# A fourth off-ring buffer for the first expert team's weights, paid for by shrinking the DMA scratch and moving the GpSimd loads to the SP queue

A Trainium2 kernel in raw Bass, reviewed for correctness before it was run.

## The reference

~~~python
import math
import jax, jax.numpy as jnp
from jax import lax
import numpy as np
D_MODEL = 2048
BATCH = 1
SEQ = 256
DEPTH = 1
CHUNK = 64
Q_BLOCK = 128
MIX_WIDTH = D_MODEL
ATTN_WIDTH = MIX_WIDTH // 2
RET_WIDTH = MIX_WIDTH - ATTN_WIDTH
ATTN_HEADS = 8
HEAD_DIM = ATTN_WIDTH // ATTN_HEADS
KV_HEADS = 2
KV_WIDTH = KV_HEADS * HEAD_DIM
IDX_HEADS = 16
IDX_DIM = 64
TOPK_MAX = 256
RET_HEADS = 8
RET_DK = RET_WIDTH // RET_HEADS
RET_DV = RET_WIDTH // RET_HEADS
ROT_BASE = 10000.0
N_GROUPS = 4
EXPERTS_PER_GROUP = 8
N_EXPERTS = N_GROUPS * EXPERTS_PER_GROUP
TOP_EXPERTS = 2
EXPERT_FF = D_MODEL // 4
EPS = 1e-6
IN_SPLITS = (ATTN_WIDTH, KV_WIDTH, KV_WIDTH,
             IDX_HEADS * IDX_DIM, IDX_DIM, IDX_HEADS,
             RET_WIDTH, RET_WIDTH, RET_WIDTH, RET_WIDTH)
IN_WIDTH = sum(IN_SPLITS)
kernel_name = "hybrid_dsa_retention_hmoe"
def rms_norm(x, g):
    xf = x.astype(jnp.float32)
    y = xf * lax.rsqrt(jnp.mean(xf * xf, axis=-1, keepdims=True) + EPS)
    return (y * g.astype(jnp.float32)).astype(x.dtype)
def layer_norm(x, w, b):
    xf = x.astype(jnp.float32)
    mu = jnp.mean(xf, axis=-1, keepdims=True)
    var = jnp.mean(jnp.square(xf - mu), axis=-1, keepdims=True)
    y = (xf - mu) * lax.rsqrt(var + EPS)
    return (y * w.astype(jnp.float32) + b.astype(jnp.float32)).astype(x.dtype)
def split_columns(a, sizes):
    out, start = [], 0
    for s in sizes:
        out.append(a[..., start:start + s])
        start += s
    return out
def rotate(x, pos):
    half = x.shape[-1] // 2
    inv = 1.0 / (ROT_BASE ** jnp.linspace(0.0, 1.0, half, dtype=jnp.float32))
    ang = pos[:, None] * inv[None, :]
    c = jnp.cos(ang)[None, :, None, :]
    s = jnp.sin(ang)[None, :, None, :]
    x1, x2 = x[..., :half], x[..., half:]
    return jnp.concatenate([x1 * c - x2 * s, x1 * s + x2 * c], axis=-1)
def dsa_attention(q, k, v, qi, ki, wi):
    B, S = q.shape[0], q.shape[1]
    topk = min(TOPK_MAX, S // 4)
    nb = S // Q_BLOCK
    key_chunk = jnp.arange(S) // CHUNK
    ki32 = ki.astype(jnp.float32)
    def to_blocks(a):
        return a.reshape((B, nb, Q_BLOCK) + a.shape[2:]).swapaxes(0, 1)
    def block(args):
        qb, qib, wib, start = args
        q_chunk = (start + jnp.arange(Q_BLOCK)) // CHUNK
        visible = key_chunk[None, :] <= q_chunk[:, None]
        dots = jnp.einsum('bthd,bsd->bths', qib.astype(jnp.float32), ki32)
        score = jnp.einsum('bths,bth->bts', jax.nn.relu(dots), wib.astype(jnp.float32))
        score = jnp.where(visible[None], score, -jnp.inf)
        _, idx = lax.top_k(score, topk)
        valid = key_chunk[idx] <= q_chunk[None, :, None]
        ks = jax.vmap(lambda kb, ib: kb[ib])(k, idx)
        vs = jax.vmap(lambda vb, ib: vb[ib])(v, idx)
        qg = qb.reshape(B, Q_BLOCK, KV_HEADS, ATTN_HEADS // KV_HEADS, HEAD_DIM)
        s = jnp.einsum('btgrd,btkgd->btgrk', qg, ks).astype(jnp.float32) * (HEAD_DIM ** -0.5)
        s = jnp.where(valid[:, :, None, None, :], s, -jnp.inf)
        p = jax.nn.softmax(s, axis=-1).astype(v.dtype)
        o = jnp.einsum('btgrk,btkgd->btgrd', p, vs)
        return o.reshape(B, Q_BLOCK, ATTN_WIDTH)
    starts = jnp.arange(nb) * Q_BLOCK
    out = lax.map(block, (to_blocks(q), to_blocks(qi), to_blocks(wi), starts))
    return out.swapaxes(0, 1).reshape(B, S, ATTN_WIDTH)
def retention(q, k, v):
    B, S, H, dk = q.shape
    dv = v.shape[-1]
    nc = S // CHUNK
    log_gamma = jnp.log1p(-jnp.exp2(-5.0 - jnp.arange(H, dtype=jnp.float32)))
    n = jnp.arange(CHUNK, dtype=jnp.float32)
    rel = n[:, None] - n[None, :]
    intra = jnp.where(rel >= 0, jnp.exp(log_gamma[:, None, None] * jnp.maximum(rel, 0.0)), 0.0)
    cross_decay = jnp.exp(log_gamma[:, None] * (n + 1.0))[..., None]
    state_decay = jnp.exp(log_gamma[:, None] * (CHUNK - 1.0 - n))[..., None]
    chunk_decay = jnp.exp(log_gamma * CHUNK)[:, None, None]
    def to_chunks(a):
        return a.reshape(B, nc, CHUNK, H, a.shape[-1]).transpose(1, 0, 3, 2, 4)
    def step(R, inp):
        qc, kc, vc = inp
        inner = jnp.einsum('bhnd,bhmd->bhnm', qc, kc) * intra
        o = jnp.einsum('bhnm,bhme->bhne', inner, vc) + jnp.einsum('bhnd,bhde->bhne', qc, R) * cross_decay
        R = R * chunk_decay + jnp.einsum('bhmd,bhme->bhde', kc * state_decay, vc)
        return R, o
    R0 = jnp.zeros((B, H, dk, dv), jnp.float32)
    _, o = lax.scan(step, R0, (to_chunks(q), to_chunks(k), to_chunks(v)))
    return o.transpose(1, 0, 3, 2, 4).reshape(B, S, H, dv)
def hier_moe(h, w_group, w_router, w1, w3, w2):
    B, S, D = h.shape
    hf = h.reshape(B * S, D)
    h32 = hf.astype(jnp.float32)
    g_logits = h32 @ w_group.astype(jnp.float32)
    g_prob = jax.nn.softmax(g_logits, axis=-1)
    g_sel = jnp.argmax(g_logits, axis=-1)
    g_gate = jnp.take_along_axis(g_prob, g_sel[:, None], axis=-1)
    e_logits = jnp.einsum('nd,gde->nge', h32, w_router.astype(jnp.float32))
    e_logits = jnp.take_along_axis(e_logits, g_sel[:, None, None], axis=1)[:, 0]
    top_v, top_i = lax.top_k(e_logits, TOP_EXPERTS)
    top_w = jax.nn.softmax(top_v, axis=-1) * g_gate
    expert_id = g_sel[:, None] * EXPERTS_PER_GROUP + top_i
    comb = jnp.sum(jax.nn.one_hot(expert_id, N_EXPERTS, dtype=jnp.float32) * top_w[..., None], axis=1)
    a = jnp.einsum('nd,edf->nef', hf, w1)
    b = jnp.einsum('nd,edf->nef', hf, w3)
    y = jnp.einsum('nef,efd->nd', jax.nn.silu(a) * b * comb[..., None].astype(h.dtype), w2)
    return y.reshape(B, S, D)
def setup_inputs(seed: int = 0) -> dict:
    key = jax.random.key(seed)
    ks = jax.random.split(key, 16)
    f32 = jnp.float32
    def nrm(k, shape, fan_in):
        return jax.random.normal(k, shape, f32) * (fan_in ** -0.5)
    def gain(k, shape):
        return 1.0 + 0.01 * jax.random.normal(k, shape, f32)
    return {
        "x": jax.random.normal(ks[0], (BATCH, SEQ, D_MODEL), f32),
        "norm1_g": gain(ks[1], (DEPTH, D_MODEL)),
        "w_in": nrm(ks[2], (DEPTH, D_MODEL, IN_WIDTH), D_MODEL),
        "q_norm_g": gain(ks[3], (DEPTH, HEAD_DIM)),
        "k_norm_g": gain(ks[4], (DEPTH, HEAD_DIM)),
        "idx_k_ln_w": gain(ks[5], (DEPTH, IDX_DIM)),
        "idx_k_ln_b": 0.01 * jax.random.normal(ks[6], (DEPTH, IDX_DIM), f32),
        "ret_norm_g": gain(ks[7], (DEPTH, RET_WIDTH)),
        "w_out": nrm(ks[8], (DEPTH, MIX_WIDTH, D_MODEL), MIX_WIDTH),
        "norm2_g": gain(ks[9], (DEPTH, D_MODEL)),
        "w_group": nrm(ks[10], (DEPTH, D_MODEL, N_GROUPS), D_MODEL),
        "w_router": nrm(ks[11], (DEPTH, N_GROUPS, D_MODEL, EXPERTS_PER_GROUP), D_MODEL),
        "w1": nrm(ks[12], (DEPTH, N_EXPERTS, D_MODEL, EXPERT_FF), D_MODEL),
        "w3": nrm(ks[13], (DEPTH, N_EXPERTS, D_MODEL, EXPERT_FF), D_MODEL),
        "w2": nrm(ks[14], (DEPTH, N_EXPERTS, EXPERT_FF, D_MODEL), EXPERT_FF),
    }
def reference(x, norm1_g, w_in, q_norm_g, k_norm_g, idx_k_ln_w, idx_k_ln_b, ret_norm_g,
              w_out, norm2_g, w_group, w_router, w1, w3, w2):
    B, S, _ = x.shape
    pos = jnp.arange(S, dtype=jnp.float32)
    idx_w_scale = (IDX_HEADS ** -0.5) * (IDX_DIM ** -0.5)
    for l in range(DEPTH):
        h = rms_norm(x, norm1_g[l])
        proj = h @ w_in[l]
        aq, ak, av, iq, ik, iw, rq, rk, rv, rg = split_columns(proj, IN_SPLITS)
        aq = rms_norm(aq.reshape(B, S, ATTN_HEADS, HEAD_DIM), q_norm_g[l])
        ak = rms_norm(ak.reshape(B, S, KV_HEADS, HEAD_DIM), k_norm_g[l])
        av = av.reshape(B, S, KV_HEADS, HEAD_DIM)
        iq = iq.reshape(B, S, IDX_HEADS, IDX_DIM)
        ik = layer_norm(ik, idx_k_ln_w[l], idx_k_ln_b[l])
        iw = iw * idx_w_scale
        attn_out = dsa_attention(aq, ak, av, iq, ik, iw)
        rq = rotate(rq.reshape(B, S, RET_HEADS, RET_DK).astype(jnp.float32), pos)
        rk = rotate(rk.reshape(B, S, RET_HEADS, RET_DK).astype(jnp.float32), pos) * (RET_DK ** -0.5)
        rv = rv.reshape(B, S, RET_HEADS, RET_DV).astype(jnp.float32)
        ret = retention(rq, rk, rv)
        ret = rms_norm(ret, ret_norm_g[l].reshape(RET_HEADS, RET_DV)).reshape(B, S, RET_WIDTH)
        ret_out = (jax.nn.silu(rg.astype(jnp.float32)) * ret).astype(x.dtype)
        mixed = jnp.concatenate([attn_out.astype(x.dtype), ret_out], axis=-1) @ w_out[l]
        x = x + mixed
        x = x + hier_moe(rms_norm(x, norm2_g[l]), w_group[l], w_router[l], w1[l], w3[l], w2[l])
    return x
_drawn_inputs = setup_inputs
def setup_inputs(seed=0):
    import zlib
    import numpy as np
    out = dict(_drawn_inputs(seed))
    spreads = {}
    factors = {'q_norm_g': 5.297,
     'k_norm_g': 6.074,
     'idx_k_ln_b': 4.309,
     'ret_norm_g': 4.447,
     'norm2_g': 3.047}
    for name, (base, spread) in spreads.items():
        noise = np.random.default_rng([zlib.crc32(name.encode()), seed]).standard_normal(out[name].shape)
        drawn = base * np.exp(spread * noise) if base else spread * noise
        out[name] = __import__('jax').numpy.asarray(drawn.astype(out[name].dtype))
    for name, factor in factors.items():
        out[name] = (out[name] * factor).astype(out[name].dtype)
    return out
~~~

## The kernel before

This version passed the check below.

Parts that the change does not touch are left out, as marked.

~~~python
import math
from contextlib import ExitStack
import numpy as np
import concourse.bass as bass
from concourse import mybir
F32 = mybir.dt.float32
F32R = mybir.dt.float32r
I32 = mybir.dt.int32
U32 = mybir.dt.uint32
ALU = mybir.AluOpType
ACT = mybir.ActivationFunctionType
AX = mybir.AxisListType.X
P = 128
SEQ, D = 256, 2048
TH = SEQ // P
C = D // P
CHUNK = 64
HEADS, HD, KV = 8, 128, 2
IH, ID = 16, 64
TOPK = min(256, SEQ // 4)
GROUPS, PER_GROUP = 4, 8
EXPERTS, FF = 32, 512
J = FF // P
EPS = 1e-6
IN_WIDTH = 1024 + 256 + 256 + 1024 + 64 + 16 + 4 * 1024
AQ, AK, AV, IQ, IK, IW, RQ, RK, RV, RG = 0, 1024, 1280, 1536, 2560, 2624, 2640, 3664, 4688, 5712
NB = 512
IN_BLOCKS = ([(IQ, NB), (IQ + NB, 304), (IQ + NB + 304, 288)] + [(AQ, NB), (AQ + NB, NB), (AK, NB)]
             + [(RQ + i * NB, NB) for i in range(8)])
BLOCKS = len(IN_BLOCKS)
SLOTS = 32
TEAM = P // SLOTS
PAIRS = TEAM // 2
WIDE = FF // 2
TEAMS = EXPERTS // TEAM
PASSES = SEQ // SLOTS
SENT, HIDDEN, OFF = -3.0e38, -1.0e38, -1.0e30
BLOCK_UNITS = 8
UNITS_IN = BLOCK_UNITS * BLOCKS
OUT_BLOCKS = D // NB
OUT_ORDER = ([(nb, e) for half in range(2) for nb in range(2) for e in range(4 * half, 4 * half + 4)]
             + [(nb, e) for nb in range(2, OUT_BLOCKS) for e in range(BLOCK_UNITS)])
UNITS = UNITS_IN + len(OUT_ORDER)
FLAT_FREE = 65
OUT_DONE = [UNITS_IN + OUT_ORDER.index((nb, BLOCK_UNITS - 1)) + 1 for nb in range(OUT_BLOCKS)]
RAW = 4
SPLIT = 4
NARROW = UNITS - 8
X_PARTS = 4
X_COLS = D // X_PARTS
RING, EXTRA = 8, 3
UP_CHUNKS, DOWN_CHUNKS = 4 * TEAM, 2 * TEAM
TEAM_CHUNKS = UP_CHUNKS + DOWN_CHUNKS
LAST_GROUP = TEAM_CHUNKS - TEAM
LAST_PIECES = [(0, 2, 0, 2), (0, 1, 2, 2), (1, 1, 2, 2)]
STORES = [(0, 2), (2, 1), (3, 1)]
IDENT, BEFORE, ONES, COS, SIN, REL, IOTA = 0, 128, 256, 384, 512, 640, 896
GID = IOTA + SEQ + 8
CONSTS = GID + EXPERTS
SSQ, RSTD, QKS, QKR, MU, VAR, M8, NEG, SUM, RCP, RETS, RETR, EPS_AT, SSQ2, RSTD2, SLOT_RSTD = (
    0, 2, 4, 24, 44, 48, 52, 68, 84, 100, 116, 132, 148, 150, 158, 160)
LOG_GAMMA = [math.log1p(-2.0 ** (-5 - h)) for h in range(HEADS)]
def first_slot(k):
    return (k + EXTRA) % RING
def chunk_slot(k):
    return k % RING
def first_landed(k):
    return 16 * ((k - EXTRA) // RING + 1)
FIRST_FILLS = [1 + sum(k % RING == slot for k in range(RING + EXTRA, TEAM_CHUNKS)) for slot in range(RING)]
def fills(slot):
    return 3 if slot % 2 == 0 else 1
def chunk_landed(k):
    slot = chunk_slot(k)
    before = k // RING if slot % 2 == 0 else 0
    return 16 * (FIRST_FILLS[slot] - fills(slot) + before + 1)
def build(nc, x, norm1_g, w_in, q_norm_g, k_norm_g, idx_k_ln_w, idx_k_ln_b, ret_norm_g, w_out,
          norm2_g, w_group, w_router, w1, w3, w2, consts, out):
    ctx = ExitStack()
    with ctx:
        def sb(name, shape, dt=F32):
            return ctx.enter_context(nc.sbuf_tensor(name, shape, dt))
        def sem(name):
            return ctx.enter_context(nc.semaphore(name))
        base = (nc.sbuf_base + 31) // 32 * 32
        ring = sb("ring", [P, RING, 4096])
        def under_ring(name, at, n, dt=F32, parts=P):
            return nc.alloc_sbuf_tensor_at(name, [parts, n], dt, offset=base + 4 * at)
        FLAT = TH * IN_WIDTH
        flat = under_ring("flat", 0, FLAT)
        idx_buf = under_ring("idx_buf", FLAT, 2048)
        p_t0 = under_ring("p_t0", FLAT + 2048, 512)
        g_rows = under_ring("g_rows", FLAT + 2048, P, parts=C)
        raw_buf = under_ring("raw_buf", 4 * 4096, RAW * 2048)
        zT_half = [under_ring(f"zT_half{i}", (6 + i) * 4096, 4096, F32R) for i in range(2)]
        side = (nc.sbuf_base + 31) // 32 * 32
        side_buf = sb("side_buf", [P, 8192])
        w_split = nc.alloc_sbuf_tensor_at("w_split", [P, 8192], F32R, offset=side)
        W_HI, W_LO = (4096, 0), (6144, 2048)
        half_buf = sb("half_buf", [P, 2048])
        spare = [nc.alloc_sbuf_tensor_at(f"spare{i}", [P, 4096], F32, offset=side + 4 * 6144 * i) for i in range(2)]
        side_t = (nc.sbuf_base + 31) // 32 * 32
        p_t1 = sb("p_t1", [P, 512])
        gr_rows = nc.alloc_sbuf_tensor_at("gr_rows", [HEADS, P], F32, offset=side_t)
        route = nc.alloc_sbuf_tensor_at("route", [P, 512], F32, offset=side_t)
        xs = sb("xs", [P, TH, D])
        buf_a = sb("buf_a", [P, 4096])
        const = sb("const", [P, CONSTS])
        st = sb("st", [P, 162])
        flag = sb("flag", [P, 1], I32)
        idx8 = sb("idx8", [P, TH, 2, 8], U32)
        gr_col = sb("gr_col", [P, HEADS])
        g_col = sb("g_col", [P, C])
        g2_col = sb("g2_col", [P, C])
        g2_gate = sb("g2_gate", [P, C])
        ps = ctx.enter_context(nc.psum_tensor("ps", [P, 8, 512], F32))
        proj = flat[:, :].rearrange("p (t n) -> p t n", t=TH)
        ident = const[:, IDENT:IDENT + P]
        before = const[:, BEFORE:BEFORE + P]
        ones = const[:, ONES:ONES + P]
        iota32 = const[:, IOTA:IOTA + EXPERTS]
        iota1 = const[:, IOTA + 1:IOTA + 1 + SEQ]
        gid = const[:, GID:GID + EXPERTS]
        z = buf_a[:, :].rearrange("p (t n) -> p t n", t=TH)
        xs_flat = xs[:, :, :].rearrange("p t n -> p (t n)")
        extra = [xs_flat, spare[0], spare[1]]
        zT = half_buf[:, :].rearrange("p (b c t) -> p b c t", b=2, c=4)
        rot = buf_a[:, 0:2048].rearrange("p (a h d) -> p a h d", a=4, h=HEADS)
        sq = buf_a[:, 0:2 * 1280].rearrange("p (t n) -> p t n", t=TH)
        gain_q = buf_a[:, 3328:3456]
        gain_k = buf_a[:, 3456:3584]
        ln_w = buf_a[:, 3584:3648]
        ln_b = buf_a[:, 3648:3712]
        ik_dup = buf_a[:, 3712:3968].rearrange("p (t n) -> p t n", t=TH)
        prob = buf_a[:, 2048:4096].rearrange("p (b h s) -> p b h s", b=4, h=2)
        inner = buf_a[:, 0:3072].rearrange("p (b n) -> p b n", b=HEADS)
        decay = buf_a[:, 3072:4096].rearrange("p (b n) -> p b n", b=4)
        relu = half_buf[:, :].rearrange("p (b n) -> p b n", b=4)
        aqT = half_buf[:, :].rearrange("p (h t) -> p h t", h=HEADS)
        iqT = idx_buf[:, :].rearrange("p (h t) -> p h t", h=IH // 2)
        rkT, rqT = aqT, iqT
        p_t = [p_t0, p_t1]
        sq_r = half_buf[:, :].rearrange("p (t n) -> p t n", t=TH)
        akT = flat[:, IQ:IQ + 512].rearrange("p (h t) -> p h t", h=KV)
        bias = flat[:, IQ + 512:IQ + 1024].rearrange("p (t s) -> p t s", t=TH)
        ikT = p_t0[:, 0:256]
        score = p_t1[:, :].rearrange("p (t s) -> p t s", t=TH)
        def zhi(c, n=1):
            return zT_half[c // 8][:, c % 8 * SEQ:(c % 8 + n) * SEQ]
        def zlo(c, n=1):
            return zT_half[c // 8][:, 2048 + c % 8 * SEQ:2048 + (c % 8 + n) * SEQ]
        def x2_block(th, nb):
            return xs[:, th, nb * NB:(nb + 1) * NB].rearrange("p (i c) -> p c i", c=C)
        def z_block(th, nb):
            return z[:, th, :].rearrange("p (c i) -> p c i", c=C)[:, :, nb * 32:nb * 32 + 32]
        def mixedT(c, n=1):
            base = (IN_WIDTH if c >= 4 else 0) + (c % 4) * SEQ
            return flat[:, base:base + n * SEQ]
        stage_g = half_buf[:, 1024:1088]
        stage_r = half_buf[:, 1088:1600].rearrange("p (g n) -> p g n", g=GROUPS)
        GATES = EXPERTS + GROUPS
        gates_parts = [(0, const[:, COS:COS + 14 * GATES].rearrange("p (c n) -> p c n", c=14)),
                       (14, route[:, 272:272 + 2 * GATES].rearrange("p (c n) -> p c n", c=2))]
        em = route[:, 0:64].rearrange("p (t e) -> p t e", t=TH)
# ... lines 164 to 173 left out
        y_sb = side_buf[:, 0:2048]
        pick_p = const[:, COS:COS + 256].rearrange("p (t e s) -> p t e s", t=TH, e=TEAM)
        gate_p = const[:, COS + 256:COS + 512].rearrange("p (t e s) -> p t e s", t=TH, e=TEAM)
        gate_T = side_buf[:, 2048:2304]
        e_sb = side_buf[:, 2304:2816]
# ... lines 179 to 190 left out
        z_done = sem("z_done")
        extra_landed = [sem(f"extra_landed{i}") for i in range(EXTRA)]
        landed = [sem(f"landed{i}") for i in range(RING)]
        x_in = [sem(f"x_in{i}") for i in range(X_PARTS)]
        ident_in, const_in, g1_in, gains_in = sem("ident_in"), sem("const_in"), sem("g1_in"), sem("gains_in")
        g_turned, g_ready = sem("g_turned"), sem("g_ready")
        ret_gain_in, g2_in, router_in = sem("ret_gain_in"), sem("g2_in"), sem("router_in")
        stored = sem("stored")
        ring_used = sem("ring_used")
        raw_first = sem("raw_first")
        raw_landed = [sem(f"raw_landed{i}") for i in range(RAW)]
        hi_done, lo_done = sem("hi_done"), sem("lo_done")
        unit_used = sem("unit_used")
        z_turned = sem("z_turned")
# ... lines 205 to 216 left out
        decay_ready, inner_ready = sem("decay_ready"), sem("inner_ready")
        ret_ssq, ret_root, ret_ready = sem("ret_ssq"), sem("ret_root"), sem("ret_ready")
        x2_done = sem("x2_done")
        ret_read, mix_hi, mix_lo, rt_hi = sem("ret_read"), sem("mix_hi"), sem("mix_lo"), sem("rt_hi")
# ... lines 221 to 279 left out
        def _(sp):
            def load_x(i):
                cols = slice(i * X_COLS, (i + 1) * X_COLS)
                sp.dma_start(xs[:, :, cols], x_t[:, :, cols]).then_inc(x_in[i], 16)
            load_x(0)
            sp.dma_start(ident, consts[:, IDENT:IDENT + P]).then_inc(ident_in, 16)
            sp.dma_start(g_rows[:, :], norm1_g.rearrange("l (c p) -> (l c) p", p=P)).then_inc(g1_in, 16)
            def load(k, number, dst=None, signal=None):
                if k < UP_CHUNKS:
                    pair, up, half, m = k // 8, k // 4 % 2, k // 2 % 2, k % 2
                    expert = bass.ds(number * TEAM + 2 * pair + m, 1)
                    src = (w3_v if up else w1_v)[expert, :, half * 4096:(half + 1) * 4096]
                else:
                    half, m = (k - UP_CHUNKS) // TEAM, k % TEAM
                    src = w2_v[bass.ds(number * TEAM + m, 1), half]
                if dst is None:
                    dst, signal = ring[:, chunk_slot(k), :], landed[chunk_slot(k)]
                sp.dma_start(dst, src.rearrange("o p n -> (o p) n")).then_inc(signal, 16)
            def load_matrix(k, number):
                pair, up, m = k // 8, k // 4 % 2, k // 2 % 2
                src = (w3_v if up else w1_v)[bass.ds(number * TEAM + 2 * pair + m, 1)]
                slot = chunk_slot(k)
                sp.dma_start(ring[:, slot:slot + 2, :].rearrange("p a n -> p (a n)"),
                             src.rearrange("o p n -> (o p) n")).then_inc(landed[slot], 16)
            def load_first(k):
                if k < RING:
                    load(k, 0, ring[:, first_slot(k), :], landed[first_slot(k)])
                else:
                    load(k, 0, extra[k - RING][:, 0:4096], extra_landed[k - RING])
            for q in range(UNITS // 2):
                if q >= RAW:
                    sp.wait_ge(lo_done, 2 * (q - RAW) + 2)
                at = raw_buf[:, q % RAW * 2048:(q % RAW + 1) * 2048]
                if 2 * q >= UNITS_IN:
                    nb, e = OUT_ORDER[2 * q - UNITS_IN]
                    src, c, col, n = w_out_v, 2 * e, nb * NB, NB
                else:
                    col, n = block_cols(q // 4)
                    src, c = w_in_v, q % 4 * 4
                if q == 0:
                    load_x(1)
                    load_x(2)
                    sp.dma_start(at[:, 0:2 * n].rearrange("p (c n) -> p c n", c=2),
                                 src[:, c:c + 2, col:col + n]).then_inc(raw_first, 16)
                    load_x(3)
                    sp.dma_start(at[:, 2 * n:4 * n].rearrange("p (c n) -> p c n", c=2),
                                 src[:, c + 2:c + 4, col:col + n]).then_inc(raw_landed[0], 16)
                else:
                    sp.dma_start(at[:, 0:4 * n].rearrange("p (c n) -> p c n", c=4),
                                 src[:, c:c + 4, col:col + n]).then_inc(raw_landed[q % RAW], 16)
                if q == FLAT_FREE:
                    sp.wait_ge(bank_full, rt_turned)
                if FLAT_FREE <= q < FLAT_FREE + 4:
                    load_first((q - FLAT_FREE - EXTRA) % RING)
            def matrices(it, number):
                for k in range(0, UP_CHUNKS, 2):
                    sp.wait_ge(ring_used, it * TEAM_CHUNKS + (k + 1 - RING + 1))
                    load_matrix(k, number)
            def team(it, number):
                matrices(it, number)
                for k in range(UP_CHUNKS, TEAM_CHUNKS):
                    sp.wait_ge(ring_used, it * TEAM_CHUNKS + (k - RING + 1))
                    load(k, number)
            def last_team(it):
                matrices(it, TEAMS - 1)
                for k in range(UP_CHUNKS, LAST_GROUP):
                    sp.wait_ge(ring_used, it * TEAM_CHUNKS + (k - RING + 1))
                    load(k, TEAMS - 1)
                for i, (j, rows, n, count) in enumerate(LAST_PIECES):
                    for m in range(TEAM):
                        k = LAST_GROUP + m
                        if i == 0:
                            sp.wait_ge(ring_used, it * TEAM_CHUNKS + (k - RING + 1))
                        src = w2_v[(TEAMS - 1) * TEAM + m, 1].rearrange("p (s n) -> p s n", s=2)
                        dst = ring[:, chunk_slot(k), :].rearrange("p (s n) -> p s n", s=2)
                        cols = slice(n * NB, (n + count) * NB)
                        sp.dma_start(dst[:, j:j + rows, cols], src[:, j:j + rows, cols]).then_inc(piece_in[i], 16)
                for n, count in STORES:
                    sp.wait_ge(added, it * 8 + (16 + TH * (n + count)))
                    cols = slice(n * NB, (n + count) * NB)
                    sp.dma_start(out_t[:, :, cols], xs[:, :, cols]).then_inc(stored, 16)
            sp.wait_ge(unit_used, NARROW)
            load_first(9)
            sp.wait_ge(lo_done, UNITS - 4)
            load_first(1)
            sp.wait_ge(unit_used, UNITS - 4)
            load_first(3)
            sp.wait_ge(lo_done, UNITS)
            load_first(2)
            sp.wait_ge(unit_used, UNITS)
            load_first(4)
            sp.wait_ge(logits_done, TH)
            sp.wait_ge(ssq_done, TH + 2 * OUT_BLOCKS)
            load_first(10)
            sp.wait_ge(z_done, 2 * OUT_BLOCKS)
            load_first(8)
            for k in range(RING + EXTRA, TEAM_CHUNKS):
                sp.wait_ge(ring_used, k - RING + 1 if k >= 2 * RING + EXTRA else k - RING - EXTRA + 1)
                load(k, 0)
            with sp.Fori(1, TEAMS - 1) as it:
                team(it, it)
            sp.wait_ge(flag_ready, 1)
            over = sp.value_load(flag[0:1, 0:1], min_val=0, max_val=1)
            with sp.If(over > 0):
                team(TEAMS - 1, TEAMS - 1)
                with sp.Fori(1, PASSES - 1) as pass_:
                    with sp.Fori(0, TEAMS) as number:
                        team(pass_ * TEAMS + number, number)
                with sp.Fori(0, TEAMS - 1) as number:
                    team(number + (PASSES - 1) * TEAMS, number)
                last_team(PASSES * TEAMS - 1)
            with sp.Else():
                last_team(TEAMS - 1)
            sp.wait_ge(stored, 16 * len(STORES))
        @block.gpsimd
        def _(pool):
            pool.wait_ge(hi_done, 7)
            for dst, src in ((gain_q, q_norm_g), (gain_k, k_norm_g), (ln_w, idx_k_ln_w), (ln_b, idx_k_ln_b)):
                pool.dma_start(dst, src.partition_broadcast(P).rearrange("p l n -> p (l n)")).then_inc(gains_in, 16)
            pool.dma_start(gr_rows[:, :], ret_norm_g.rearrange("l (h d) -> (l h) d", d=HD)).then_inc(ret_gain_in, 16)
            pool.dma_start(const[:, P:CONSTS], consts[:, P:CONSTS]).then_inc(const_in, 16)
            pool.wait_ge(gains_in, 64)
            for th in range(TH):
                pool.wait_ge(qk_scaled, th + 1)
                a_q = proj[:, th, AQ:AK].rearrange("p (h d) -> p h d", d=HD)
                a_k = proj[:, th, AK:AV].rearrange("p (h d) -> p h d", d=HD)
                pool.tensor_tensor(a_q, a_q, gain_q.unsqueeze(1).broadcast_to([P, HEADS, HD]), ALU.mult)
                pool.tensor_tensor(a_k, a_k, gain_k.unsqueeze(1).broadcast_to([P, KV, HD]), ALU.mult).then_inc(qk_done, 1)
            n = 0
            pool.wait_ge(const_in, 16)
            for part, blocks in ((RQ, 8), (RK, 10)):
                pool.wait_ge(evacuated, 2 * blocks)
                for th in range(TH):
                    v = proj[:, th, part:part + 1024].rearrange("p (h a d) -> p h a d", h=HEADS, a=2)
                    cos = const[:, COS + th * 64:COS + th * 64 + 64].unsqueeze(1).broadcast_to([P, HEADS, 64])
                    sin = const[:, SIN + th * 64:SIN + th * 64 + 64].unsqueeze(1).broadcast_to([P, HEADS, 64])
                    pool.tensor_tensor(rot[:, 0], v[:, :, 0, :], cos, ALU.mult)
                    pool.tensor_tensor(rot[:, 1], v[:, :, 1, :], sin, ALU.mult)
                    pool.tensor_tensor(rot[:, 2], v[:, :, 0, :], sin, ALU.mult)
                    pool.tensor_tensor(rot[:, 3], v[:, :, 1, :], cos, ALU.mult).then_inc(pool_order, 1)
                    n += 1
                    pool.wait_ge(pool_order, n)
                    pool.tensor_tensor(v[:, :, 0, :], rot[:, 0], rot[:, 1], ALU.subtract)
                    pool.tensor_tensor(v[:, :, 1, :], rot[:, 2], rot[:, 3], ALU.add).then_inc(rotated, 1)
                    pool.wait_ge(rotated, n)
            pool.wait_ge(ret_ready, 2)
            pool.dma_start(g2_col[:, :], norm2_g.rearrange("l (p c) -> p (l c)", c=C)).then_inc(g2_in, 16)
            pool.dma_start(g2_gate[:, :].rearrange("p (q c) -> p q c", q=4),
                           norm2_g.rearrange("l (q p c) -> p (l q) c", q=4, c=4)).then_inc(g2_in, 16)
            pool.dma_start(stage_g.rearrange("p (q n) -> p q n", q=4), w_group.rearrange("l (q p c) g -> p (l q) (c g)", q=4, c=4)).then_inc(router_in, 16)
            for g in range(GROUPS):
                pool.dma_start(stage_r[:, g].rearrange("p (q n) -> p q n", q=4),
                               w_router[0, g].rearrange("(q p c) e -> p q (c e)", q=4, c=4)).then_inc(router_in, 16)
            for nb in range(OUT_BLOCKS):
                for th in range(TH):
                    pool.wait_ge(x2_done, 2 * nb + th + 1)
                    pool.tensor_copy(z_block(th, nb), x2_block(th, nb)).then_inc(z_done, 1)
            pool.wait_ge(z_done, 2 * OUT_BLOCKS)
            pool.wait_ge(ring_used, 3 * TEAM)
            for nb in range(OUT_BLOCKS):
                for th in range(TH):
                    pool.tensor_copy(x2_block(th, nb), z_block(th, nb)).then_inc(acc_ready, 1)
        @block.scalar
        def _(act):
            def norm_root(dst, src, n, signal):
                nc.scalar.activation(dst, src, ACT.Sqrt, bias=st[:, EPS_AT:EPS_AT + 1], scale=1.0 / n).then_inc(signal, 1)
            act.wait_ge(eps_set, 1)
            nc.scalar.activation(st[:, RSTD:RSTD + 1], st[:, EPS_AT:EPS_AT + 1], ACT.Sqrt).then_inc(warmed, 1)
            act.wait_ge(g_turned, 1)
            nc.scalar.copy(g_col[:, :], ps[:, 7, 0:C]).then_inc(g_ready, 1)
            act.wait_ge(g_ready, 1)
            def round_z(k):
                act.wait_ge(z_turned, k + 1)
                for c in (2 * k, 2 * k + 1):
                    nc.scalar.activation(zhi(c), ps[:, k, c % 2 * 256:(c % 2 + 1) * 256],
                                         ACT.Copy, scale=g_col[:, c:c + 1]).then_inc(zT_hi_done, 1)
            def square_x(th):
                nc.scalar.activation((half_buf, idx_buf)[th][:, :], xs[:, th, :], ACT.Square,
                                     accum_out=st[:, SSQ + th:SSQ + th + 1]).then_inc(ssq_done, 1)
            def round_unit(u):
# ... lines 460 to 465 left out
                elif u >= SPLIT:
                    act.wait_ge(unit_used, u - SPLIT + 1)
                nc.scalar.copy(split(W_HI, u), raw(u)).then_inc(hi_done, 1)
            def evacuate(pos):
                col, n = block_cols(pos)
                act.wait_ge(unit_used, BLOCK_UNITS * (pos + 1))
                for th in range(TH):
                    nc.scalar.activation(proj[:, th, col:col + n], ps[:, 2 * (pos % 2) + th, 0:n],
                                         ACT.Silu if col >= RG else ACT.Copy,
                                         scale=st[:, RSTD + th:RSTD + th + 1]).then_inc(evacuated, 1)
            def take(kind, what, dst, extra=None, func=None):
                act.wait_ge(bank_full, number[(kind, what)] + 1)
                if extra is not None:
                    act.wait_ge(*extra)
                src = bank(kind, what)
                src = src[:, 0:dst.shape[-1]] if len(dst.shape) == 2 else src
                if func is None:
                    nc.scalar.copy(dst, src).then_inc(act_freed, 1)
                else:
                    nc.scalar.activation(dst, src, func).then_inc(act_freed, 1)
            def flat2(ap):
                return ap.rearrange("p c t -> p (c t)")
# ... lines 488 to 511 left out
            def decays(*hs):
                for hh in hs:
                    if hh >= 4:
                        act.wait_ge(inner_ready, hh - 3)
                    nc.scalar.activation(decay[:, hh % 4, :], const[:, REL:REL + 256], ACT.Exp,
                                         scale=LOG_GAMMA[hh]).then_inc(decay_ready, 1)
            def square_x2(nb):
# ... lines 519 to 530 left out
            for u in range(UNITS):
# ... lines 532 to 568 left out
                if u == 57:
                    act.wait_ge(qk_ssq, 2)
                    norm_root(st[:, QKR:QKR + 20], st[:, QKS:QKS + 20], HD, qk_root)
                if u == 62:
                    take("ak", 0, flat2(akT))
# ... lines 574 to 604 left out
                if u in (107, 109):
                    for k in range(u - 107, u - 105):
                        act.wait_ge(bank_full, number[("ro", k)] + 1)
                        col = 2 * k * HD
                        o = bank("ro", k).rearrange("p (h t d) -> p h t d", h=2, t=2)
                        nc.scalar.activation(sq_r[:, :, col:col + 2 * HD].rearrange("p t (h d) -> p h t d", h=2), o,
                                             ACT.Square).then_inc(ret_read, 1)
                        nc.scalar.copy(proj[:, :, RQ + col:RQ + col + 2 * HD].rearrange("p t (h d) -> p h t d", h=2),
                                       o).then_inc(act_freed, 1)
                if u == UNITS_IN - 1:
# ... lines 615 to 618 left out
                if u == 113:
                    act.wait_ge(ret_ssq, 2)
                    norm_root(st[:, RETR:RETR + 16], st[:, RETS:RETS + 16], HD, ret_root)
                if u == 120:
                    for k in range(4):
# ... lines 624 to 639 left out
            def gathered(g, js=range(4)):
                for j in js:
                    act.wait_ge(gather_done, g * 4 + (j + 1))
                    for cc in range(4):
                        c = 4 * j + cc
                        last = nc.scalar.activation(h_e[:, c, :], ps[:, 2 + j % 2, cc * P:(cc + 1) * P], ACT.Copy,
                                                    scale=g2_col[:, c:c + 1])
                    last.then_inc(h_e_ready, 1)
            act.wait_ge(g2_in, 32)
            gathered(0, (0, 1))
            act.wait_ge(bias_ready, TH)
# ... lines 651 to 682 left out
            def last_team(it):
                activate(it)
                turned(it, more=False)
                for n in range(4):
                    act.wait_ge(y_whole, n + 1)
# ... lines 688 to 699 left out
        def _(v):
# ... lines 701 to 705 left out
            V = nc.vector
# ... lines 707 to 713 left out
            def rest_unit(u):
                v.wait_ge(hi_done, u + 1)
                V.tensor_tensor(split(W_LO, u), raw(u), split(W_HI, u).bitcast(F32), ALU.subtract).then_inc(lo_done, 1)
            ik = proj[:, :, IK:IK + ID]
# ... lines 718 to 729 left out
            def finish_ik():
                v.wait_ge(ik_root, 1)
                v.wait_ge(gains_in, 64)
                ordered(V.reciprocal(st[:, VAR:VAR + 2], st[:, VAR:VAR + 2]))
                for th in range(TH):
                    ordered(V.scalar_tensor_tensor(ik[:, th], ik[:, th], st[:, VAR + th:VAR + th + 1], ln_w,
                                                   ALU.mult, ALU.mult))
                    V.tensor_tensor(ik_dup[:, th, 0:ID], ik[:, th], ln_b, ALU.add)
                    V.tensor_tensor(ik_dup[:, th, ID:2 * ID], ik[:, th], ln_b, ALU.add).then_inc(index_ready, 1)
                ordered(V.memset(score, 0.0))
            def qk_squares(th):
                v.wait_ge(qk_squared, th + 1)
                V.tensor_reduce(st[:, QKS + heads * th:QKS + heads * (th + 1)],
                                sq[:, th, :].rearrange("p (h d) -> p h d", d=HD), AX, ALU.add).then_inc(qk_ssq, 1)
            def qk_scale(th):
                if th == 0:
# ... lines 746 to 748 left out
                r = st[:, QKR + heads * th:QKR + heads * (th + 1)]
                V.tensor_tensor(part, part, r.unsqueeze(2).broadcast_to([P, heads, HD]), ALU.mult).then_inc(qk_scaled, 1)
            dots = [(th, jj, par) for th, jn in ((0, 2), (1, 4)) for jj in range(jn) for par in range(2)]
            def index_scores(*ns):
# ... lines 753 to 830 left out
            def ret_gate(th):
                v.wait_ge(evacuated, TH * BLOCKS)
                V.tensor_tensor(ret[:, th], ret[:, th], rg[:, th], ALU.mult).then_inc(ret_ready, 1)
            def rest_mixed(i):
                v.wait_ge(mix_hi, i + 1)
# ... lines 836 to 847 left out
            def router_weights():
                v.wait_ge(router_in, 80)
                v.wait_ge(g2_in, 32)
                for c0, part in gates_parts:
                    n = part.shape[1]
# ... lines 853 to 935 left out
            def mark(ins):
                order[0] += 1
                ins.then_inc(dve_order, 1)
                return order[0]
            def top(th, a, src):
                n = mark(V.max(top8[:, th, a, :], src))
                v.wait_ge(dve_order, n)
# ... lines 943 to 979 left out
            ordered(V.scalar_tensor_tensor(posm, ps[:, 1, 0:2 * EXPERTS].rearrange("p (t e) -> p t e", t=TH), 1.0, sel,
                                           ALU.add, ALU.mult))
            def slots(src, g):
                pass_, number = (g >> 3) & (PASSES - 1), g & (TEAMS - 1)
                it = iota1[:, bass.ds(pass_ * SLOTS, SLOTS)].unsqueeze(1).unsqueeze(1).broadcast_to([P, TH, TEAM, SLOTS])
# ... lines 985 to 1063 left out
        def _(pe):
# ... lines 1065 to 1076 left out
            pe.wait_ge(g1_in, 16)
            nc.tensor.transpose(ps[:, 7, 0:C], g_rows[:, :], const[0:C, IDENT:IDENT + C]).then_inc(g_turned, 1)
            for k in range(8):
                turn_x(k)
# ... lines 1081 to 1170 left out
            def retain(*ks):
                for k in ks:
                    b = fill("ro", k)
                    pe.wait_ge(inner_ready, 2 * k + 2)
                    for i in range(2):
                        s_h = inner[:, 2 * k + i, :]
                        rv = [proj[:, th, RV + (2 * k + i) * HD:RV + (2 * k + i + 1) * HD] for th in range(TH)]
                        mm(b[:, i * 256:i * 256 + P], s_h[:, 0:P], rv[0], start=True, stop=True)
                        mm(b[:, i * 256 + P:i * 256 + 2 * P], s_h[:, P:2 * P], rv[0], start=True, stop=False)
                        last = mm(b[:, i * 256 + P:i * 256 + 2 * P], s_h[:, 2 * P:3 * P], rv[1], start=False, stop=True)
                    last.then_inc(bank_full, 1)
            def turn_z2(nb):
# ... lines 1183 to 1204 left out
            for u in range(UNITS):
                project(u)
                if u == 118:
                    pe.wait_ge(ret_ready, 2)
                    for i in range(4):
                        turn("rt", i, head_pair(RQ, i))
# ... lines 1211 to 1217 left out
                if u == 24:
                    pe.wait_ge(ret_gain_in, 16)
                    turn("gr", 0, [gr_rows[:, :]])
                if u == 30:
                    pe.wait_ge(index_ready, 2)
# ... lines 1223 to 1277 left out
            for _ in range(3):
                mm(ps[:, 0, :], ident, const[:, 0:NB], start=True, stop=True)
            pe.wait_ge(sel_ready, 1)
            mm(ps[:, 1, 0:2 * EXPERTS], before, sel.rearrange("p t e -> p (t e)"), start=True, stop=False)
            mm(ps[:, 1, EXPERTS:2 * EXPERTS], ones, sel[:, 0, :], start=False, stop=True).then_inc(ranks_done, 1)
            mm(ps[:, 6, 0:EXPERTS], ones, sel[:, 0, :], start=True, stop=False)
            mm(ps[:, 6, 0:EXPERTS], ones, sel[:, 1, :], start=False, stop=True).then_inc(totals_done, 1)
            def gather(g, j):
                if j == 3:
# ... lines 1287 to 1307 left out
            def landed_first(k):
                if k < RING:
                    pe.wait_ge(landed[first_slot(k)], 16)
                    return ring[:, first_slot(k), :]
                if k < RING + EXTRA:
                    pe.wait_ge(extra_landed[k - RING], 16)
                    return extra[k - RING][:, 0:4096]
                pe.wait_ge(landed[chunk_slot(k)], first_landed(k))
                return ring[:, chunk_slot(k), :]
# ... lines 1317 to 1401 left out
            def last_team(it):
# ... lines 1403 to 1409 left out
                def piece(i):
                    j0, rows, n0, count = LAST_PIECES[i]
                    pe.wait_ge(piece_in[i], 16 * TEAM)
                    for n in range(n0, n0 + count):
                        for j in range(j0, j0 + rows):
                            for m in range(TEAM):
                                part = slice(SLOTS * m, SLOTS * (m + 1))
                                at = j * D + n * NB
                                last = mm(ps[part, 4 + n, :], hm_lhsT(m, 2 + j),
                                          ring[:, chunk_slot(LAST_GROUP + m), at:at + NB], start=False, stop=(j == 1))
                        if j0 + rows == 2:
                            last.then_inc(y_whole, 1)
# ... lines 1422 to 1442 left out
                with pe.Fori(TEAMS - 1, PASSES * TEAMS - 1) as it:
                    team(it)
                last_team(PASSES * TEAMS - 1)
            with pe.Else():
                last_team(TEAMS - 1)
def constants():
    t = np.zeros((P, CONSTS), np.float32)
    p = np.arange(P)
    t[:, IDENT:IDENT + P] = np.eye(P)
    t[:, BEFORE:BEFORE + P] = p[:, None] < p[None, :]
    t[:, ONES:ONES + P] = 1.0
    inv = np.float32(1.0) / (np.float32(10000.0) ** np.linspace(0.0, 1.0, HD // 2, dtype=np.float32))
    ang = (np.arange(SEQ, dtype=np.float32)[:, None] * inv[None, :]).astype(np.float32)
    for th in range(TH):
        a = ang[th * P:(th + 1) * P]
        t[:, COS + th * 64:COS + th * 64 + 64] = np.cos(a)
        t[:, SIN + th * 64:SIN + th * 64 + 64] = np.sin(a)
    rel = np.arange(256)[None, :] - p[:, None]
    t[:, REL:REL + 256] = np.where(rel >= 0, rel, 1e9)
    t[:, IOTA:GID] = np.arange(SEQ + 8)
    t[:, GID:CONSTS] = np.arange(EXPERTS) // PER_GROUP
    return t
NAMES = ["x", "norm1_g", "w_in", "q_norm_g", "k_norm_g", "idx_k_ln_w", "idx_k_ln_b", "ret_norm_g", "w_out",
         "norm2_g", "w_group", "w_router", "w1", "w3", "w2"]
def kernel(**inputs):
    import concourse.bacc as bacc
    from concourse.bass_utils import run_bass_kernel_spmd
    nc = bacc.Bacc("TRN2", target_bir_lowering=False, num_devices=1)
    arrays = {f"{name}_dram": np.ascontiguousarray(inputs[name]) for name in NAMES}
    arrays["consts_dram"] = constants()
    args = [nc.dram_tensor(name, a.shape, F32, kind="ExternalInput").ap() for name, a in arrays.items()]
    out = nc.dram_tensor("out_dram", [1, SEQ, D], F32, kind="ExternalOutput").ap()
    build(nc, *args, out)
    r = run_bass_kernel_spmd(nc, [arrays], core_ids=[0])
    return r.results[0]["out_dram"]
~~~

## The change

The first team's weights should start arriving earlier. A new 16 KiB-per-partition buffer `place` becomes the fourth entry of `extra`, and chunk 11 is loaded into it during the projection, at `q == 40`. The space comes from reducing the dynamic DMA scratch to 128 bytes. GpSimd therefore no longer issues DMAs, and its gain, constant, gate and router loads move to the SP queue at `q == 5` and `q == 63`.

~~~diff
--- before.py
+++ after.py
@@ -47,9 +47,9 @@
 SPLIT = 4
 NARROW = UNITS - 8
 X_PARTS = 4
 X_COLS = D // X_PARTS
-RING, EXTRA = 8, 3
+RING, EXTRA = 8, 4
 UP_CHUNKS, DOWN_CHUNKS = 4 * TEAM, 2 * TEAM
 TEAM_CHUNKS = UP_CHUNKS + DOWN_CHUNKS
 LAST_GROUP = TEAM_CHUNKS - TEAM
 LAST_PIECES = [(0, 2, 0, 2), (0, 1, 2, 2), (1, 1, 2, 2)]
@@ -111,8 +111,9 @@
         gr_col = sb("gr_col", [P, HEADS])
         g_col = sb("g_col", [P, C])
         g2_col = sb("g2_col", [P, C])
         g2_gate = sb("g2_gate", [P, C])
+        place = sb("place", [P, 4096])
         ps = ctx.enter_context(nc.psum_tensor("ps", [P, 8, 512], F32))
         proj = flat[:, :].rearrange("p (t n) -> p t n", t=TH)
         ident = const[:, IDENT:IDENT + P]
         before = const[:, BEFORE:BEFORE + P]
@@ -121,9 +122,9 @@
         iota1 = const[:, IOTA + 1:IOTA + 1 + SEQ]
         gid = const[:, GID:GID + EXPERTS]
         z = buf_a[:, :].rearrange("p (t n) -> p t n", t=TH)
         xs_flat = xs[:, :, :].rearrange("p t n -> p (t n)")
-        extra = [xs_flat, spare[0], spare[1]]
+        extra = [xs_flat, spare[0], spare[1], place[:, :]]
         zT = half_buf[:, :].rearrange("p (b c t) -> p b c t", b=2, c=4)
         rot = buf_a[:, 0:2048].rearrange("p (a h d) -> p a h d", a=4, h=HEADS)
         sq = buf_a[:, 0:2 * 1280].rearrange("p (t n) -> p t n", t=TH)
         gain_q = buf_a[:, 3328:3456]
@@ -306,8 +307,25 @@
                     load(k, 0, ring[:, first_slot(k), :], landed[first_slot(k)])
                 else:
                     load(k, 0, extra[k - RING][:, 0:4096], extra_landed[k - RING])
             for q in range(UNITS // 2):
+                if q == 5:
+                    for dst, src in ((gain_q, q_norm_g), (gain_k, k_norm_g), (ln_w, idx_k_ln_w), (ln_b, idx_k_ln_b)):
+                        sp.dma_start(dst, src.partition_broadcast(P).rearrange("p l n -> p (l n)")).then_inc(gains_in, 16)
+                    sp.dma_start(gr_rows[:, :], ret_norm_g.rearrange("l (h d) -> (l h) d", d=HD)).then_inc(ret_gain_in, 16)
+                    sp.dma_start(const[:, P:CONSTS], consts[:, P:CONSTS]).then_inc(const_in, 16)
+                if q == 40:
+                    load_first(11)
+                if q == 63:
+                    sp.wait_ge(ret_ready, 2)
+                    sp.dma_start(g2_col[:, :], norm2_g.rearrange("l (p c) -> p (l c)", c=C)).then_inc(g2_in, 16)
+                    sp.dma_start(g2_gate[:, :].rearrange("p (q c) -> p q c", q=4),
+                                 norm2_g.rearrange("l (q p c) -> p (l q) c", q=4, c=4)).then_inc(g2_in, 16)
+                    sp.dma_start(stage_g.rearrange("p (q n) -> p q n", q=4),
+                                 w_group.rearrange("l (q p c) g -> p (l q) (c g)", q=4, c=4)).then_inc(router_in, 16)
+                    for g in range(GROUPS):
+                        sp.dma_start(stage_r[:, g].rearrange("p (q n) -> p q n", q=4),
+                                     w_router[0, g].rearrange("(q p c) e -> p q (c e)", q=4, c=4)).then_inc(router_in, 16)
                 if q >= RAW:
                     sp.wait_ge(lo_done, 2 * (q - RAW) + 2)
                 at = raw_buf[:, q % RAW * 2048:(q % RAW + 1) * 2048]
                 if 2 * q >= UNITS_IN:
@@ -392,13 +410,8 @@
                 last_team(TEAMS - 1)
             sp.wait_ge(stored, 16 * len(STORES))
         @block.gpsimd
         def _(pool):
-            pool.wait_ge(hi_done, 7)
-            for dst, src in ((gain_q, q_norm_g), (gain_k, k_norm_g), (ln_w, idx_k_ln_w), (ln_b, idx_k_ln_b)):
-                pool.dma_start(dst, src.partition_broadcast(P).rearrange("p l n -> p (l n)")).then_inc(gains_in, 16)
-            pool.dma_start(gr_rows[:, :], ret_norm_g.rearrange("l (h d) -> (l h) d", d=HD)).then_inc(ret_gain_in, 16)
-            pool.dma_start(const[:, P:CONSTS], consts[:, P:CONSTS]).then_inc(const_in, 16)
             pool.wait_ge(gains_in, 64)
             for th in range(TH):
                 pool.wait_ge(qk_scaled, th + 1)
                 a_q = proj[:, th, AQ:AK].rearrange("p (h d) -> p h d", d=HD)
@@ -421,16 +434,8 @@
                     pool.wait_ge(pool_order, n)
                     pool.tensor_tensor(v[:, :, 0, :], rot[:, 0], rot[:, 1], ALU.subtract)
                     pool.tensor_tensor(v[:, :, 1, :], rot[:, 2], rot[:, 3], ALU.add).then_inc(rotated, 1)
                     pool.wait_ge(rotated, n)
-            pool.wait_ge(ret_ready, 2)
-            pool.dma_start(g2_col[:, :], norm2_g.rearrange("l (p c) -> p (l c)", c=C)).then_inc(g2_in, 16)
-            pool.dma_start(g2_gate[:, :].rearrange("p (q c) -> p q c", q=4),
-                           norm2_g.rearrange("l (q p c) -> p (l q) c", q=4, c=4)).then_inc(g2_in, 16)
-            pool.dma_start(stage_g.rearrange("p (q n) -> p q n", q=4), w_group.rearrange("l (q p c) g -> p (l q) (c g)", q=4, c=4)).then_inc(router_in, 16)
-            for g in range(GROUPS):
-                pool.dma_start(stage_r[:, g].rearrange("p (q n) -> p q n", q=4),
-                               w_router[0, g].rearrange("(q p c) e -> p q (c e)", q=4, c=4)).then_inc(router_in, 16)
             for nb in range(OUT_BLOCKS):
                 for th in range(TH):
                     pool.wait_ge(x2_done, 2 * nb + th + 1)
                     pool.tensor_copy(z_block(th, nb), x2_block(th, nb)).then_inc(z_done, 1)
@@ -1466,9 +1471,9 @@
          "norm2_g", "w_group", "w_router", "w1", "w3", "w2"]
 def kernel(**inputs):
     import concourse.bacc as bacc
     from concourse.bass_utils import run_bass_kernel_spmd
-    nc = bacc.Bacc("TRN2", target_bir_lowering=False, num_devices=1)
+    nc = bacc.Bacc("TRN2", target_bir_lowering=False, num_devices=1, dynamic_dma_scratch_size=128)
     arrays = {f"{name}_dram": np.ascontiguousarray(inputs[name]) for name in NAMES}
     arrays["consts_dram"] = constants()
     args = [nc.dram_tensor(name, a.shape, F32, kind="ExternalInput").ap() for name, a in arrays.items()]
     out = nc.dram_tensor("out_dram", [1, SEQ, D], F32, kind="ExternalOutput").ap()
~~~

## The check

The check is the build for the chip, then a run in the instruction-level simulator with its race detector on. The run must end, and the outputs must be finite and agree with the reference within bounds. The ways it can end:

A. it passes
B. a data race: two accesses to the same memory (SBUF, PSUM or DRAM) that nothing orders, a PSUM bank conflict among them
C. a semaphore race: a wait that different increments can meet, or an increment or clear that is not ordered with a wait and can change what the wait sees
D. deadlock or hang: instructions wait on each other for ever, whether the build finds the cycle, the simulator stops, or the run times out
E. NaN or inf turns up in an output or on the way
F. wrong values: finite, but they differ from the reference by more than the check allows
G. a read of memory that was never written or still holds another tile's data, or an access out of bounds
H. the build refuses the kernel: no space, an operand or instruction that the hardware rules do not allow, or a check of the builder such as low-precision accumulation
I. the chip stops the program with an error

## The review, before the run

**First-team slot map (least trusted).** `EXTRA` feeds `first_slot(k) = (k + EXTRA) % RING`, so chunks 0..7 move from slots 3,4,5,6,7,0,1,2 to slots 4,5,6,7,0,1,2,3. The loads in the projection loop follow it: `load_first((q - FLAT_FREE - EXTRA) % RING)` for q = 65..68 now gives chunks 4,5,6,7, in slots 0..3. Those slots lie under `flat`, `idx_buf` and `p_t0`, as before.

The loads after the loop carry literal chunk numbers (1, 3, 2, 4) that the diff leaves alone. They matched `EXTRA = 3`. With 4:

- `sp.wait_ge(lo_done, UNITS - 4)` then `load_first(1)`: the target was slot 4 and is now slot 5. `raw_buf` starts at 4*4096, so slot 4 is raw buffers 0 and 1 and slot 5 is raw buffers 2 and 3. UNITS is 144. `lo_done` at 140 frees q = 68 and 69, which use raw 0 and 1. Slot 5 holds q = 70 and 71, units 140..143. ACT's `nc.scalar.copy(split(W_HI, u), raw(u))` and DVE's `rest_unit(u)` still have to read them. SP has not even waited for those raw loads to land. This is an unordered DMA write against DVE reads, and against the raw DMA writes.
- `sp.wait_ge(unit_used, UNITS - 4)` then `load_first(3)`: the target was slot 6 and is now slot 7, which is `zT_half[1]`. The last four units are nb = 3, e = 4..7, hence c = 8..15, and `zhi`/`zlo` place those in `zT_half[1]`. PE still reads it, so this is a second unordered pair.
- `load_first(2)` now goes to slot 6 after `lo_done` reaches UNITS. By then `unit_used` has passed 140, so this is safe.
- `load_first(4)` loads chunk 4 into slot 0 a second time.
- Chunk 0 (slot 4) is never loaded. PE's `landed_first(0)` waits for `landed[4]` at 16. The only other early fill of slot 4 is chunk 12, which waits for `ring_used` at 1. That is a hang, but it comes after the two overwrites, and the race detector should speak first.

**Counts that do scale.**
- Chunks 12..19 replace chunk k-12 and wait for `ring_used` at k-11. Chunks 20..23 replace k-8 and wait for k-7.
- `first_landed` gives 32 for chunks 12..19 and 48 for 20..23, which is correct if each slot has one first fill.
- `FIRST_FILLS` becomes 2 for slots 0..3 and 3 for slots 4..7, and `chunk_landed` follows from it.
- `extra_landed` grows with `EXTRA`. `pool.wait_ge(ring_used, 3 * TEAM)` is 12 and still covers chunk 8 in `xs`.

**Space.** The visible allocations come to about 229,056 bytes per partition with `place`. The 128-byte scratch makes 229,184, against 229,376. The Trainium skill, "SBUF — State Buffer", gives 224 KiB active and calls the reserve the SWDGE descriptor ring. The fit is tight, and builder constants or hidden allocations could matter. The GpSimd block is shown whole and has no DMA left that needs the ring.

**Moved loads.**
- `gains_in` still totals 64, `router_in` 80 and `g2_in` 32, and every wait is for the full total.
- At q = 5 SP has passed `lo_done` ≥ 2 instead of `hi_done` ≥ 7. No shown code touches the gain parts of `buf_a`, `gr_rows` or the rest of `const` that early.
- At q = 63 `sp.wait_ge(ret_ready, 2)` precedes the raw load of units 126 and 127. PE needs `ret_ready` at u = 118, and ACT leads by at most SPLIT = 4. The gate work therefore comes before DVE needs unit 126, and raw data through unit 125 is already issued. There is no cycle here.
- The staging parts of `half_buf` keep the same `ret_ready` guard. Pool's `z` copies are still ordered by `x2_done`.
- Chunk 11 at q = 40 goes to `place`, which nothing else uses.

No arithmetic changes, so numerics are not a concern. If the races were tolerated, the missing chunk 0 would hang PE.

A 2%, B 75%, C 2%, D 13%, E 0%, F 1%, G 1%, H 6%, I 0%.

Forecast: B

## The result

The version failed with a data race.

~~~text
RaceCondition: Single-core race (core 0)
WRITE(ring) without proper synchronization with prior op WRITE(raw_buf_53) that updates raw_landed2 to 288, but this WRITE only waited on raw_landed2 >= 272. Both are SDMA packets (numbered per (queue, engine) ring, over the whole run, in the order their producers registered them): prior is packets on HWDGE queue of SP (qSPDynamicHW) engines 0,1,2,3,4,5,6,7,8,9,10,11,12,13,14,15 (#95 on engine 0); current is packets on HWDGE queue of SP (qSPDynamicHW) engines 0,1,2,3,4,5,6,7,8,9,10,11,12,13,14,15 (#98 on engine 0): same ring (engine 0), but no packet from #95 up to (not including) #98 carries  [cut]
Prior Instruction I-228 :  SP DMACopy wait:S[lo_done]>=134 out=[dt.float32@raw_buf_53_set+4096:[[8192, 128], [512, 4], [1, 512]]] in=[dt.float32@w_out_dram_set+2098688:[[2048, 128], [262144, 4], [1, 512]]] queue=qSPDynamicHW mode=Copy oob_is_err=True cce_op=AluOpType.bypass single_packet=False ant_dge_precooked=True  update:S[raw_landed2]+=16
Current Instruction I-234 :  SP DMACopy wait:S[lo_done]>=140 out=[dt.float32@ring_set+20480:[[32768, 128], [1, 4096]]] in=[dt.float32@w1_dram_set+1048576:[[8192, 128], [1, 4096]]] queue=qSPDynamicHW mode=Copy oob_is_err=True cce_op=AluOpType.bypass single_packet=False ant_dge_precooked=True  update:S[landed5]+=16
~~~

## The repair

A later version passed the same check. Against the failing version:

~~~diff
--- before.py
+++ after.py
@@ -373,25 +373,25 @@
                         cols = slice(n * NB, (n + count) * NB)
                         sp.dma_start(dst[:, j:j + rows, cols], src[:, j:j + rows, cols]).then_inc(piece_in[i], 16)
                 for n, count in STORES:
                     sp.wait_ge(added, it * 8 + (16 + TH * (n + count)))
                     cols = slice(n * NB, (n + count) * NB)
                     sp.dma_start(out_t[:, :, cols], xs[:, :, cols]).then_inc(stored, 16)
             sp.wait_ge(unit_used, NARROW)
             load_first(9)
             sp.wait_ge(lo_done, UNITS - 4)
+            load_first(0)
+            sp.wait_ge(unit_used, UNITS - 4)
+            load_first(2)
+            sp.wait_ge(lo_done, UNITS)
             load_first(1)
-            sp.wait_ge(unit_used, UNITS - 4)
+            sp.wait_ge(unit_used, UNITS)
             load_first(3)
-            sp.wait_ge(lo_done, UNITS)
-            load_first(2)
-            sp.wait_ge(unit_used, UNITS)
-            load_first(4)
             sp.wait_ge(logits_done, TH)
             sp.wait_ge(ssq_done, TH + 2 * OUT_BLOCKS)
             load_first(10)
             sp.wait_ge(z_done, 2 * OUT_BLOCKS)
             load_first(8)
             for k in range(RING + EXTRA, TEAM_CHUNKS):
                 sp.wait_ge(ring_used, k - RING + 1 if k >= 2 * RING + EXTRA else k - RING - EXTRA + 1)
                 load(k, 0)
             with sp.Fori(1, TEAMS - 1) as it:
~~~

## Why

The change sets `RING, EXTRA = 8, 4`. `EXTRA` feeds `return (k + EXTRA) % RING`, so each of chunks 0 to 7 of the first team moves one ring slot up. The loads inside the projection loop follow by formula: q = 65 to 68 now load chunks 4 to 7 into slots 0 to 3. The loads after the loop name chunks by literal number: `load_first(1)`, `load_first(3)`, `load_first(2)`, `load_first(4)`. Each stands behind a wait chosen for the old tenant of its old slot, and the change left them alone.

With `EXTRA` at 3, chunk 1 went to slot 4. With 4 it goes to slot 5. `raw_buf` starts at `4 * 4096` and holds four buffers of 2048, so slot 4 covers raw buffers 0 and 1, and slot 5 covers raw buffers 2 and 3.

UNITS is 112 + 32 = 144, so q runs from 0 to 71. Raw buffer 2 is last filled at q = 70 and raw buffer 3 at q = 71. Those loads feed units 140 to 143. The wait before the chunk load is `sp.wait_ge(lo_done, UNITS - 4)`, which is 140. It proves only that units 0 to 139 have been split, that is q up to 69.

The message matches number for number.

- The prior instruction waits for `lo_done` at 134, and 2 * (q - 4) + 2 = 134 gives q = 70. Its output offset, 4096, is raw buffer 2.
- q = 70 is the 18th load on that semaphore (q = 2, 6, ..., 70), so it raises `raw_landed2` to 288. The split of units 132 and 133 needed only the 17th, at q = 66, which is 272.
- The current instruction waits for `lo_done` at 140 and writes at offset 20480 = 5 * 4096, which is slot 5. Its source offset 1048576 is expert 1 of `w1`, and it raises `landed5`. That is chunk 1.

Two DMA writes to the same bytes therefore had no completion wait between them. Sharing SP's queue did not satisfy the checker.

The line of the repair that removes this report is `load_first(1)` placed after `sp.wait_ge(lo_done, UNITS)`. At 144, units 140 to 143 have been landed, rounded and subtracted, so slot 5 is free. This is a cure: the wait now covers the slot's real last users.

The other lines mend further consequences of the same shift, none of which the failing run reported.

- `load_first(0)` fills slot 4 after `lo_done` 140, which covers units 136 to 139 of q = 68 and 69. Chunk 0 had no load at all.
- `load_first(3)` moves behind `unit_used` 144, because its slot 7 is `zT_half[1]`. The last four units, with c = 8 to 15, belong to that half.
- `load_first(4)` is dropped, since the loop already loads chunk 4 into slot 0.
- `load_first(2)` moves earlier, behind `unit_used` 140. Slot 6 was safe at the old place too, so this is not needed for the race.

In the repaired order, chunks 0 to 7 fill slots 4 to 7 and 0 to 3, once each. The repair leaves `place`, the 128-byte scratch and the moved loads as they were and passes, so none of those was at fault.

Had the race been tolerated (not run), PE's `pe.wait_ge(landed[first_slot(k)], 16)` for chunk 0 would need slot 4. The next load of slot 4 is chunk 12, behind `ring_used` at 1. The line that raises `ring_used` is left out; if PE raises it only after using chunk 0, the two wait for each other. The second load of chunk 4 would also raise `landed[0]` to 32 early, the value PE awaits for chunk 16. The evidence does not settle which would show first.

## On a chip

It could do harm on a chip: chunk 1's weights can overwrite the last `w_out` rows in the raw buffers before ACT and DVE read them, or be overwritten by them. The Trainium skill, "DMA: Bandwidth & Descriptors", says that two DMAs on one queue are not ordered by that queue and that the ordering a kernel author has is the completion semaphore. The missing load of chunk 0 would probably also stop PE; that rests on the code and was not run.

## The review in hindsight

The review was right, and the deciding step was to recompute `first_slot` for each literal chunk number after the loop and compare the new slot with the tenant its wait protects. It placed chunk 1 in slot 5, put units 140 to 143 there, and noted that SP "has not even waited for those raw loads to land". That is the pair of writes the tool reports.

It also named the slot 7 overlap, the second load of chunk 4 and the absent chunk 0, all of which the repair addresses. It left one consequence undrawn. "`load_first(4)` loads chunk 4 into slot 0 a second time" also means `landed[0]` reaches 32 early, which is what `first_landed(16)` waits for. The statement that the counts are correct "if each slot has one first fill" carried the condition that this breaks.

## What to carry to other kernels

When a constant moves a mapping from chunk to slot, find every call that names a chunk by literal number and recompute its slot. A wait placed before such a load was chosen for the tenant of the old slot, so check it against the last readers and last writers of the new slot, on every engine and queue, with real semaphore values. Then list the slots filled, because a shifted mapping can also leave one chunk unloaded and load another twice. Two DMA writes from SP's queue to the same bytes still need a completion wait between them.
